# A change to a kernel

A Trainium2 kernel in raw Bass. Each change is traced through the code before it is run; then its result is given, and at the end why.

## The inputs

From the reference program:

~~~python
D_MODEL = 1024
BATCH = 1
SEQ = 512
DEPTH = 1
D_MIX = D_MODEL
ATTN_HEAD_DIM = 64
ATTN_HEADS = (D_MIX // 2) // ATTN_HEAD_DIM
ATTN_KV_HEADS = 2
ATTN_WIDTH = ATTN_HEADS * ATTN_HEAD_DIM
ATTN_KV_WIDTH = ATTN_KV_HEADS * ATTN_HEAD_DIM
WINDOW = 128
BLOCK = 128
ROPE_THETA = 10000.0
GLA_HEADS = 4
GLA_WIDTH = D_MIX - ATTN_WIDTH
GLA_DV = GLA_WIDTH // GLA_HEADS
GLA_DK = GLA_DV // 2
GLA_QK_WIDTH = GLA_HEADS * GLA_DK
GLA_GATE_RANK = 16
GLA_GATE_TAU = 16.0
GLA_CHUNK = 64
D_FF = 2816
PLE_DIM = 256
EPS = 1e-6
IN_SIZES = (ATTN_WIDTH, ATTN_KV_WIDTH, ATTN_KV_WIDTH,
            GLA_QK_WIDTH, GLA_QK_WIDTH, GLA_WIDTH, GLA_GATE_RANK, GLA_WIDTH)
D_IN = sum(IN_SIZES)
DEPTH_2 = 2
CHUNK = 64
Q_BLOCK = 128
ROPE_THETA_2 = 500000.0
ROPE_FRACTION = 4
NORM_EPS = 1e-6
N_MIXERS = 2
DIFF_HEAD_DIM = 64
DIFF_HEADS = D_MODEL // (2 * DIFF_HEAD_DIM)
DIFF_V_DIM = 2 * DIFF_HEAD_DIM
DSA_HEAD_DIM = 64
DSA_HEADS = D_MODEL // DSA_HEAD_DIM
DSA_Q_RANK = D_MODEL // 4
def setup_inputs(seed=0):
    out = dict(first_inputs(seed))
    for name, value in second_inputs(seed + 1).items():
        if name != "x":
            out[name + "_2"] = value
    return out
def setup_inputs(seed=0):
    import zlib
    import numpy as np
    out = dict(_drawn_inputs(seed))
    spreads = {}
    factors = {'q_norm': 7.131,
     'k_norm': 6.378,
     'attn_sinks': 7.237,
     'gla_b_gate': 2.745,
     'ple_gate_norm': 4.716,
     'norm_mix_2': 2.681,
     'norm_mlp_2': 2.733,
     'diff_q_norm_2': 5.074,
     'diff_k_norm_2': 5.011,
     'diff_lam_k1_2': 6.801,
     'diff_subln_2': 4.07,
     'dsa_cq_norm_2': 7.723,
     'dsa_q_norm_2': 8.0,
     'dsa_k_norm_2': 8.0}
    for name, (base, spread) in spreads.items():
        noise = np.random.default_rng([zlib.crc32(name.encode()), seed]).standard_normal(out[name].shape)
        drawn = base * np.exp(spread * noise) if base else spread * noise
        out[name] = __import__('jax').numpy.asarray(drawn.astype(out[name].dtype))
    for name, factor in factors.items():
        out[name] = (out[name] * factor).astype(out[name].dtype)
    return out
~~~

## The kernel

This version passes the check below. Parts that the changes do not touch are left out, as marked.

~~~python
from contextlib import ExitStack
import math
import numpy as np
import concourse.bass as bass
from concourse import mybir
F32 = mybir.dt.float32
F32R = mybir.dt.float32r
BF16 = mybir.dt.bfloat16
I32 = mybir.dt.int32
U8 = mybir.dt.uint8
ALU = mybir.AluOpType
ACT = mybir.ActivationFunctionType
AX = mybir.AxisListType
P = 128
D = 1024
S = 512
KT = D // P
NT = S // P
BC = 256
EPS = 1e-6
BIG = 1e30
HD = 64
# ... lines 23 to 26 left out
TOPK = 128
LAM_INIT = 0.8 - 0.6 * math.exp(0.0)
LEVELS = [64, 32, 16, 8, 4, 2, 1]
# ... lines 30 to 36 stand in the diff
G_ROWS = 87
NORM_GAIN = [G_FFN1, G_MIX, G_FFN2, G_PLEG, G_MIX0, G_MLP0, G_MIX1, G_MLP1]
def constants():
# ... lines 40 to 42 left out
    sel = np.zeros((P, 3, 46), np.float32)
# ... lines 44 to 61 left out
    qi, kj = p[:, None], np.arange(2 * P)[None]
# ... lines 63 to 77 left out
    at, n = {}, 0
# ... lines 79 to 96 left out
def program(nc, io, out):
    at = plan()
    NB = at["end"]
    ctx = ExitStack()
    with ctx:
        def sb(name, shape, dt=F32):
            return ctx.enter_context(nc.sbuf_tensor(name, shape, dt))
        sems = {}
        def sem(name):
            if name not in sems:
                sems[name] = ctx.enter_context(nc.semaphore(name))
            return sems[name]
# ... lines 109 to 115 left out
        KB = KT * S * 4
# ... lines 117 to 124 left out
        xg2_hi, xg2_lo, h2_hi, h2_lo, free_x2, free_h2 = h_hi, h_lo, xg_hi, xg_lo, free_h, free_x
        level = alias("level", [P, 8, P], U8, 2 * KB + 14 * S * 4)
        wgu = alias("wgu", [16, 256], F32, 2 * KB + 15 * S * 4)
        rstd = alias("rstd", [P, S], F32, 4 * KB)
        rstd_tok = sb("rstd_tok", [P, NT])
        buf_a = sb("buf_a", [P, 2, S])
        buf_b = sb("buf_b", [P, 2, S])
        buf_c = sb("buf_c", [P, 2, S])
        buf_d_at = nc.sbuf_base() if callable(nc.sbuf_base) else nc.sbuf_base
        buf_d = sb("buf_d", [P, 2, S])
        ssq = alias("ssq", [P, S], F32, 4 * KB + S * 4)
        sq = alias("sq", [P, 2, S], F32, 4 * KB + 2 * S * 4)
# ... lines 137 to 139 left out
        rs_sq = sb("rs_sq", [P, P])
# ... lines 141 to 148 left out
        gcol = sb("gcol", [P, 8])
        ident = sb("ident", [P, P])
        ident_bf = sb("ident_bf", [P, P], BF16)
        sel = sb("sel", [P, 3, 46])
# ... lines 153 to 155 left out
        mask_bf = sb("mask_bf", [P, 5 * P], BF16)
        mean = sb("mean", [P, P])
# ... lines 158 to 163 stand in the diff
        def use(name, kind, v=0):
            if name in ("a2", "a3"):
                per = {"_oc": KT, "_hi": 0}.get(kind, KT * NT)
                return sem("pairs" + kind), v + (per if name == "a3" else 0)
            users = {"_hi": ("gla", "sub", "cq"), "_rot": ("gq",), "_sin": ("gq",), "_cos": ("gq",),
                     "_out": ("gq", "gla", "sub", "cq")}.get(kind, tuple(TILES))
# ... lines 170 to 176 stand in the diff
            return sem(f"rope_back{r % 2}"), 32 * (r // 2 + 1)
        def rows(w, k0, nk):
            return w[P * k0:P * (k0 + nk), :].rearrange("(k p) f -> p k f", p=P)
        def wait_lo(e, c, j=0):
            e.wait_ge(sem("lo_done"), 2 * j + (c + 1))
        def load(e, c, j, src, nk=KT, cols=BC):
            if c >= 2 or not isinstance(j, int):
                e.wait_ge(sem("lo_done"), 2 * j + (c - 1))
            dst = w_raw[:, c % 2, :].rearrange("p (k f) -> p k f", f=BC)[:, 0:nk, 0:cols]
            e.dma_start(dst, src).then_inc(sem(f"landed{c % 2}"), 16)
# ... lines 187 to 190 left out
        def hi(e, c, j=0):
            if c >= NB:
                return
            e.wait_ge(sem(f"landed{c % 2}"), 16 * j + 16 * (c // 2 + 1))
            if c >= 2:
                e.wait_ge(sem("pe_blk"), 2 * j + (c - 1))
            n = used(c)
            e.activation(w_hi[:, c % 2, 0:n], w_raw[:, c % 2, 0:n], ACT.Copy).then_inc(sem("hi_done"), 1)
        def lo(e, c, j=0):
            if c >= NB:
                return
            e.wait_ge(sem("hi_done"), 2 * j + (c + 1))
            n = used(c)
            e.tensor_tensor(w_lo[:, c % 2, 0:n], w_raw[:, c % 2, 0:n], w_hi[:, c % 2, 0:n].bitcast(F32),
                            ALU.subtract).then_inc(sem("lo_done"), 1)
        def two(c, m):
            return bank[2 * (c % 2) + m]
        def pair_bank(c, t):
            return two(c, t % 2)
# ... lines 210 to 223 left out
        k2 = arena[:, 0:4096].rearrange("p (k t) -> p k t", t=S)
        v2 = arena[:, 4096:8192].rearrange("p (n f) -> p n f", n=NT)
        q2 = free_h2[:, 0:KT, :]
        qi = arena[:, 8192:10240].rearrange("p (k t) -> p k t", t=S)
        ki = arena[:, 10240:10752]
# ... lines 229 to 235 stand in the diff
        cross_of = cross_at.rearrange("p (m h t) i -> p m h (t i)", m=2, h=2)
# ... lines 237 to 255 left out
        first_mask, band_mask, chunk_mask = mask_bf[:, 0:512], mask_bf[:, 256:512], mask_bf[:, 512:640]
# ... lines 257 to 259 left out
        GN = {
            "gq": dict(tiles=[(aq[:, t, :], t, t, gcol[:, 0:1]) for t in range(4)] + [(ak, 4, 4, gains[:, G_KN:G_KN + 1])],
                       pairs=[aq[:, 0:2, :], aq[:, 2:4, :], ak.unsqueeze(1)], sel=0),
            "dq": dict(tiles=[(q2[:, t, :], q2[:, t, :], t, gcol[:, 1:2]) for t in range(KT)], sel=0,
                       pairs=[q2[:, 2 * i:2 * i + 2, :] for i in range(4)]),
            "dk": dict(tiles=[(k2[:, t, :], k2[:, t, :], t, gains[:, G_DK:G_DK + 1]) for t in range(KT)], sel=0,
                       pairs=[k2[:, 2 * i:2 * i + 2, :] for i in range(4)]),
# ... lines 267 to 274 stand in the diff
                        pairs=[q2[:, 2 * i:2 * i + 2, :] for i in range(4)]),
# ... lines 276 to 281 stand in the diff
        def spread_bank(i):
# ... lines 283 to 292 left out
        def _(sp):
# ... lines 294 to 363 left out
                    sp.wait_ge(sem("pe_blk"), at["mix"])
# ... lines 365 to 376 left out
            sp.wait_ge(sem("pe_blk"), at["wout1"] + 1)
# ... lines 378 to 380 left out
            def load_proj():
                c = at["proj"]
                sp.wait_ge(sem("lo_done"), c - 1)
                sp.dma_start(w_raw[:, c % 2, :].rearrange("p (k f) -> p k f", k=2),
                             rows(io["ple_w_proj"][0], 0, 2)).then_inc(sem(f"landed{c % 2}"), 16)
# ... lines 386 to 392 stand in the diff
                    sp.dma_start(buf_a[HD * h:HD * h + HD, r % 2, :],
                                 z[HD * h:HD * h + 16, 4 * i:4 * i + 4, :]).then_inc(packed(r)[0], 16)
            def scatter(r, z, i):
                sp.wait_ge(sem("rope_sum"), r + 1)
                for h in range(2):
                    sp.dma_start(z[HD * h:HD * h + 16, 4 * i:4 * i + 4, :],
                                 buf_b[HD * h:HD * h + HD, r % 2, :]).then_inc(turned_back(r)[0], 16)
# ... lines 400 to 429 left out
            sp.wait_ge(sem("evac"), c + 4)
            for h in range(2):
                sp.dma_start(buf_a[HD * h:HD * h + HD, 0, :], qi[HD * h:HD * h + 16, 0:4, :]).then_inc(packed(PACK["qi"])[0], 16)
# ... lines 433 to 457 stand in the diff
            y = arena[:, 0:4096].rearrange("p (n d) -> p n d", n=NT)
# ... lines 459 to 463 left out
        def _(pe):
            def mm(out, lhsT, rhs, start=True, stop=True):
                return pe.matmul(out, lhsT, rhs, start=start, stop=stop)
# ... lines 467 to 473 left out
                    pe.wait_ge(sem("evac"), 2 * j + (c - 1))
# ... lines 475 to 485 left out
                        last.then_inc(sem("pe_blk"), 1)
# ... lines 487 to 497 left out
                        last.then_inc(sem("pe_blk"), 1)
# ... lines 499 to 513 left out
            def ffn(name, groups, p, gated, between=None, before_down=None):
                for g, tiles in enumerate(groups):
# ... lines 516 to 532 left out
                    if between and g < 2:
                        between(g)
            def gn_stat(name, i):
                d = GN[name]
                pe.wait_ge(*use(name, "_sq", i + 1))
                if i == 0 and use(name, "_rms")[1]:
                    pe.wait_ge(*use(name, "_rms"))
                for j in range(d["pairs"][i].shape[1]):
                    idx = d["tiles"][2 * i + j][2]
                    first, final = 2 * i + j == 0, 2 * i + j == len(d["tiles"]) - 1
# ... lines 543 to 552 left out
                idx = GN[name]["tiles"][i][2]
# ... lines 554 to 565 left out
            def rope_turn(r):
                pe.wait_ge(*packed(r))
                if r:
                    pe.wait_ge(sem("rope_sin"), r)
                mm(bank[5], rot[:], buf_a[:, r % 2, :]).then_inc(sem("rope_rot"), 1)
# ... lines 571 to 604 left out
            pe.wait_ge(sem("evac"), c + 4)
# ... lines 606 to 660 left out
            pe.wait_ge(sem("evac"), c + 10)
# ... lines 662 to 737 left out
            def wout(name, p, waits, first=0):
                for i in range(first, 4):
                    blk(at[name] + i, a=hidden(p), waits=waits if i == 0 else {})
# ... lines 741 to 756 left out
            last.then_inc(sem("pe_blk"), 1)
            wout1_half(1, range(4, KT)).then_inc(sem("pe_blk"), 1)
# ... lines 759 to 816 left out
            tok_blk(c + 8, after=lambda t: gn_stat("dk", 3) if t == 1 else None, a=xg(4))
# ... lines 818 to 843 stand in the diff
                    last.then_inc(use(name, "_s")[0], 1)
                def transposes(u):
                    g, n = units[u]
                    pe.wait_ge(*use(name, "_prob", u + 1))
# ... lines 848 to 853 stand in the diff
                                                    free_x2[:, 2 * (u % 3) + cc, J * P:(J + 1) * P], ident[:])
# ... lines 855 to 861 left out
                def values(u):
                    g, n = units[u]
# ... lines 864 to 869 stand in the diff
                                dst = bank[6 + u // NT % 2][HD * cc:HD * cc + HD, u % NT * P:(u % NT + 1) * P]
                                v = v2[:, J, (2 * g + cc) * HD:(2 * g + cc + 1) * HD]
                            else:
# ... lines 873 to 880 stand in the diff
# ... lines 881 to 884 left out
            pe.wait_ge(sem("evac"), c + 12)
            pe.wait_ge(sem("rope_sin"), 4)
# ... lines 887 to 907 left out
                       ki[hs, 0:(n + 1) * P]).then_inc(sem("dots"), 1)
# ... lines 909 to 913 left out
                        pe.wait_ge(sem("up_copied"), (0 if n_tiles == 4 else 3) + t - 1)
# ... lines 915 to 918 left out
                    last.then_inc(sem("up_mm") if t < n_tiles - 1 else sem("pe_blk"), 1)
# ... lines 920 to 922 left out
                pe.wait_ge(sem("evac"), c + 3)
# ... lines 924 to 926 left out
            def in_k1(k):
# ... lines 928 to 933 left out
                if k == 5:
                    gn_stat("sk", 0)
# ... lines 936 to 971 stand in the diff
            blk(c + 2, a=xg(6), ms=(0,), after=lambda k: gn_step("cq", k - 5) if k in (5, 6) else None)
            up(c + 3, 4, 2 * BC, after=lambda t: gn_stat("kx", 0) if t == 1 else None)
# ... lines 974 to 976 left out
            up(c + 7, KT, 4 * BC, after=in_uq)
# ... lines 978 to 987 stand in the diff
# ... lines 988 to 995 left out
        def _(act):
            def a(out_, in_, f, **kw):
                return act.activation(out_, in_, f, **kw)
# ... lines 999 to 1018 left out
                        act.wait_ge(sem("evac"), 2 * j + (c + 1))
# ... lines 1020 to 1045 left out
                            act.wait_ge(sem("evac"), c + i + 1)
# ... lines 1047 to 1053 left out
            def gn_square(name, i):
                src = GN[name]["pairs"][i]
                if name != "sub" and use(name, "_msq", i)[1]:
                    act.wait_ge(*use(name, "_msq", i))
                a(squares(name, i)[:, 0:src.shape[1], :], src, ACT.Square).then_inc(use(name, "_sq")[0], 1)
            def gn_rms(name):
                act.wait_ge(*use(name, "_msq", len(GN[name]["pairs"])))
                if use(name, "_rs")[1]:
                    act.wait_ge(*use(name, "_rs"))
                a(rs_sq[:], bank[4][:, 0:P], ACT.Sqrt, bias=eps[:]).then_inc(use(name, "_rms")[0], 1)
            def gn_split(name, dst):
                for i, (z, o, idx, g) in enumerate(GN[name]["tiles"]):
# ... lines 1066 to 1105 left out
                    act.wait_ge(sem("evac"), c + i + 1)
# ... lines 1107 to 1156 left out
            act.wait_ge(sem("evac"), at["mix"] + 10)
# ... lines 1158 to 1166 left out
            def wout(name, p):
                c = at[name]
                for i in range(4):
                    act.wait_ge(sem("evac"), c + i + 1)
                    fin(p, 2 * i)
                    fin(p, 2 * i + 1)
                    hi(act, c + 2 + i)
# ... lines 1174 to 1185 left out
                            act.wait_ge(sem("pe_blk"), c + 1)
# ... lines 1187 to 1200 left out
                act.wait_ge(sem("evac"), c + i + 1)
# ... lines 1202 to 1211 left out
                    act.wait_ge(sem("evac"), c + i + 1)
# ... lines 1213 to 1215 left out
            def pairs_attention(name, dsa):
                units = MASK_UNITS if dsa else PAIR_UNITS
                def exp(u):
                    w, so = (units[u][1] + 1) * P, 8 * (u % 4)
                    act.wait_ge(*use(name, "_m", u + 1))
# ... lines 1221 to 1227 stand in the diff
                    w = (units[u][1] + 1) * P
# ... lines 1229 to 1233 left out
                    else:
                        last = a(free_x2[:, 8 + 2 * (u % 2), 0:w], bank[4 + u % 2][:, 0:w], ACT.Copy)
                    last.then_inc(use(name, "_ptc")[0], 1)
# ... lines 1237 to 1243 stand in the diff
                        a(q2[:, g, :], bank[6 + g % 2], ACT.Copy).then_inc(use(name, "_oc")[0], 1)
                        if g % 2:
                            act.wait_ge(*use(name, "_oc", g + 1))
                            gn_square("sub", g // 2)
                exp(0)
                exp(1)
                for u, (g, n) in enumerate(units):
                    ptc(u)
                    if u + 2 < len(units):
# ... lines 1253 to 1261 stand in the diff
            wout("wout2", 5)
# ... lines 1263 to 1265 left out
            def relus(n, heads=range(8)):
                for hh in heads:
                    u, w = 8 * (n - 1) + hh, (n + 1) * P
                    act.wait_ge(sem("dots"), u + 1)
                    if u >= 2:
                        act.wait_ge(sem("dot_acc"), u - 1)
                    a(buf_c[:, u % 2, 0:w], bank[6 + u % 2][:, 0:w], ACT.Relu).then_inc(sem("dot_relu"), 1)
# ... lines 1273 to 1275 left out
                        act.wait_ge(sem("up_mm"), done + t + 1)
                    else:
                        act.wait_ge(sem("pe_blk"), b + 1)
                    a(dst[:, t, :], pair_bank(b, t), ACT.Copy).then_inc(sem("up_copied") if t < n - 1 else sem("evac"), 1)
                    if between:
                        between(t)
            def v_copies(b, f0):
                act.wait_ge(sem("pe_blk"), b + 1)
                for t in range(NT):
                    last = a(v2[:, t, f0:f0 + BC], two(b, t // 2)[:, (t % 2) * BC:(t % 2 + 1) * BC], ACT.Copy,
                             scale=rstd_tok[:, t:t + 1])
                last.then_inc(sem("evac"), 1)
            hi(act, c + 2)
            act.wait_ge(sem("evac"), c + 1)
# ... lines 1290 to 1294 left out
            act.wait_ge(sem("evac"), c + 3)
# ... lines 1296 to 1300 left out
            act.wait_ge(sem("evac"), c + 5)
# ... lines 1302 to 1325 stand in the diff
            for u in range(1, 2 * NT, 2):
# ... lines 1327 to 1329 left out
                a(arena[:, n * D + b * S:n * D + b * S + S], bank[4 + u % 4], ACT.Copy).then_inc(sem("y_copied"), 1)
        @block.vector
        def _(dve):
            chain = [0]
            def link(ins):
                chain[0] += 1
                ins.then_inc(sem("dve_chain"), 1)
                dve.wait_ge(sem("dve_chain"), chain[0])
            def tt(o, x, y, op):
                return dve.tensor_tensor(o, x, y, op)
# ... lines 1340 to 1355 left out
                dve.wait_ge(sem("pe_blk"), 2 * j + (c + 1))
                for m in ms:
                    last = tt(dst[:, m, :], two(c, m), rstd[:], ALU.mult)
                last.then_inc(sem("evac"), 1)
            def evac_tok(c, dst, f0):
                dve.wait_ge(sem("pe_blk"), c + 1)
# ... lines 1362 to 1364 left out
                last.then_inc(sem("evac"), 1)
            def residual(c, i, scale, p_next):
                dve.wait_ge(sem("pe_blk"), c + i + 1)
# ... lines 1368 to 1370 left out
                last.then_inc(sem("evac"), 1)
# ... lines 1372 to 1386 left out
                        dve.wait_ge(sem("evac"), 2 * j + (c + 2))
# ... lines 1388 to 1398 left out
                            dve.wait_ge(sem("evac"), 2 * j + (c + s_ + 1))
# ... lines 1400 to 1422 left out
            def gn_rsqrt(name):
                dve.wait_ge(*use(name, "_rms", 1))
                link(dve.reciprocal(rs_sq[:], rs_sq[:]))
                for n in range(NT):
                    last = dve.tensor_copy(rs_wide[0:16, n * P:(n + 1) * P], rs_sq[32 * n:32 * n + 16, :])
                link(last)
                link(dve.tensor_copy(rs_hi[:], rs_wide))
                tt(rs_lo[:], rs_wide, rs_hi[:].bitcast(F32), ALU.subtract).then_inc(use(name, "_rs")[0], 1)
            def gn_scale(name, i):
                z, o, idx, g = GN[name]["tiles"][i]
# ... lines 1433 to 1453 left out
            def rope(r):
                dve.wait_ge(sem("rope_rot"), r + 1)
                if r >= 2:
                    dve.wait_ge(*turned_back(r - 2))
                tt(buf_b[:, r % 2, :], bank[5], sin_t[:], ALU.mult).then_inc(sem("rope_sin"), 1)
                dve.wait_ge(sem("rope_sin"), r + 1)
                dve.wait_ge(sem("rope_cos"), r + 1)
                tt(buf_b[:, r % 2, :], buf_b[:, r % 2, :], buf_a[:, r % 2, :], ALU.add).then_inc(sem("rope_sum"), 1)
# ... lines 1462 to 1464 left out
                tiles = GN[name]["tiles"]
# ... lines 1466 to 1534 left out
            dve.wait_ge(sem("pe_blk"), c + 3)
# ... lines 1536 to 1538 left out
            last.then_inc(sem("evac"), 1)
            lo(dve, c + 4)
            dve.wait_ge(sem("pe_blk"), c + 4)
            tt(glr, two(c + 3, 0)[0:16, :], rstd[0:16, :], ALU.mult).then_inc(sem("evac"), 1)
# ... lines 1543 to 1729 left out
            for i in range(4):
                evac_tok(c + 8 + i, v2, i * BC)
                lo(dve, c + 10 + i)
                for t in (range(4), range(4, 8), (), ())[i]:
# ... lines 1734 to 1746 stand in the diff
                    link(dve.reciprocal(sm[:, so + 4:so + 6], sm[:, so + 2:so + 4]))
                    p0, p1 = (free_x2[:, 2 * (u % 3) + cc, 0:w] for cc in range(2))
                    if dsa:
                        ts(p0, p0, sm[:, so + 4:so + 5], None, ALU.mult)
                        ts(p1, p1, sm[:, so + 5:so + 6], None, ALU.mult).then_inc(use(name, "_prob")[0], 1)
                    else:
# ... lines 1753 to 1756 left out
                            dve.wait_ge(*use(name, "_t", u - 1))
# ... lines 1758 to 1768 stand in the diff
                    if u + 2 < len(units):
                        smax(u + 2)
                    if dsa and u % NT == 1 and u > NT:
                        out_tile(u // NT - 1)
# ... lines 1773 to 1779 stand in the diff
                residual(at["wout2"], i, 1.0, 5)
# ... lines 1781 to 1784 left out
            def index_sum(n, between=None):
                w = (n + 1) * P
                sc = index_score[n][:, 0:w]
                for hh in range(8):
                    u = 8 * (n - 1) + hh
                    dve.wait_ge(sem("dot_relu"), u + 1)
                    if hh == 0:
                        ts(sc, buf_c[:, u % 2, 0:w], widx[:, n, 0:1], None, ALU.mult).then_inc(sem("dot_acc"), 1)
                    else:
                        dve.wait_ge(sem("dot_acc"), u)
                        stt(sc, buf_c[:, u % 2, 0:w], widx[:, n, hh:hh + 1], sc, ALU.mult, ALU.add).then_inc(sem("dot_acc"), 1)
                    if between:
# ... lines 1797 to 1805 stand in the diff
                    dve.match_replace(sc, top8, sc, -3e38).then_inc(sem("taken"), 1)
                    dve.wait_ge(sem("taken"), turn)
            def mask(n):
                ts(kmask[:, n - 1, 0:(n + 1) * P], index_score[n][:, 0:(n + 1) * P], -2e38, -BIG, ALU.is_gt,
                   ALU.mult).then_inc(sem("kmask_done"), 1)
# ... lines 1811 to 1822 left out
            dve.tensor_scalar(widx, bank[7].rearrange("p (n f) -> p n f", f=P)[:, :, HD:HD + 8],
                              (8 ** -0.5) * (HD ** -0.5), None, ALU.mult).then_inc(sem("widx_read"), 1)
            rope(PACK["qi"])
            rope(PACK["kx"])
# ... lines 1827 to 1876 stand in the diff
                residual(at["wout3"], i, 1.0, 7)
# ... lines 1878 to 1922 left out
            pool.wait_ge(sem("pe_blk"), at["mix"] + 10)
# ... lines 1924 to 1948 left out
    arrays, io = {}, {}
# ... lines 1950 to 1952 left out
        io[name] = nc.dram_tensor("in_" + name, a.shape, mybir.dt.from_np(a.dtype), kind="ExternalInput").ap()
# ... lines 1954 to 1957 left out
~~~

## The check

Each version is built for the chip and then run in the instruction-level simulator with its race detector on. The run must end, and the outputs must be finite and agree with the reference within bounds. A version can fail by a data race, a semaphore race, a deadlock, NaN or inf, wrong values, a read of memory that it has not written, or a refusal by the build. The simulator fills memory that was never written with NaN and refuses most reads of bytes that still belong to an earlier tile. The race detector takes semaphore waits and drains, with what follows from them, as order. Queue order serves between TensorE's matmuls and transposes, except in the row-tile case below; on another engine it does not order a compute instruction's write after an earlier compute instruction's read, whatever the distance. It also counts as data races, when nothing orders them, two engines on one PSUM bank and 32-partition quadrant, reads included; two matmuls from different row tiles of one tiling mode into one bank and quadrant; and two Pool instructions in which different Q7 cores both read or both write the same 16 partitions, the cores being counted from each operand's start partition. A wait on an engine's compute instruction covers its earlier compute instructions. Most reads of SBUF or PSUM bytes last written under another tensor's name are refused, padding included.

## Change 1, to the kernel above

~~~diff
--- before.py
+++ after.py
@@ -30,7 +30,7 @@
 TWO_PI = 2 * math.pi
 ROUND = 1.5 * 2.0 ** 23
 PAIR_UNITS = [(g, n) for g in range(KT) for n in (3, 1, 2, 0)]
-MASK_UNITS = [(g, n) for n in range(NT) for g in range(KT)]
+MASK_UNITS = [(g, n) for n in range(1, NT) for g in range(KT)]
 G_FFN1, G_MIX, G_FFN2, G_PLEG, G_PLE, G_MIX0, G_MLP0, G_MIX1, G_MLP1 = range(0, 72, 8)
 G_QN, G_KN, G_GLA, G_DQ, G_DK, G_SUB, G_SQ, G_SK, G_CQ, G_BG, G_LQ, G_LK, G_SINK = (
     72, 73, 74, 75, 76, 77, 78, 79, 80, 82, 84, 85, 86)
@@ -158,6 +158,8 @@
         eps = sb("eps", [P, 1])
         one = sb("one", [P, 1])
         sm = sb("sm", [P, 96])
+        rs_q = sb("rs_q", [P, NT, 2 * KT])
+        sm0 = sb("sm0", [P, 6, 8])
         psum = ctx.enter_context(nc.psum_tensor("psum", [P, 8, S], F32))
         bank = [psum[:, i, :] for i in range(8)]
         TILES = {"gq": 5, "gla": 4, "dq": 8, "dk": 8, "sub": 8, "cq": 2, "kx": 1, "sk": 8, "sq": 8}
@@ -170,7 +172,7 @@
             each = {"_rms": lambda n: 1, "_rs": lambda n: 1, "_sq": lambda n: (TILES[n] + 1) // 2,
                     "_msq": lambda n: (TILES[n] + 1) // 2}.get(kind, TILES.get)
             return sem("norm" + kind), v + sum(each(n) for n in users[:users.index(name)])
-        PACK = {"dq": 0, "dk": 2, "qi": 4, "kx": 5, "sk": 6, "sq": 8}
+        PACK = {"dq": 0, "dk": 2, "qi": 4, "kx": 5, "sq": 6, "sk": 8}
         def packed(r):
             return sem(f"rope_in{r % 2}"), 32 * (r // 2 + 1) - (16 if r % 2 and r >= PACK["kx"] else 0)
         def turned_back(r):
@@ -229,7 +231,14 @@
         cq_hi, cq_lo = h2_lo[:, 0:2, :], h2_lo[:, 2:4, :]
         cq = free_h2[:, 0:2, :]
         kw = free_h2[:, 2, :]
-        index_score = [None, free_h2[:, 13, :], free_h2[:, 12, :], free_h2[:, 14, :]]
+        index_score = [None, free_h2[:, 13, :], free_h2[:, 12, :], rstd[:]]
+        p0 = [b[:, :, :] for b in (buf_c, buf_d)]
+        pt0 = [b[:, :, :] for b in (buf_a, buf_b)]
+        sq_sq = v2.rearrange("p n f -> p (n f)").rearrange("p (k t) -> p k t", t=S)
+        def bank0(h):
+            return psum[:, 6 - 2 * h:8 - 2 * h, :]
+        def heads8(v):
+            return v.rearrange("p c (g k) -> p (c g) k", k=P)
         emb_sum, emb_rms, pos_row = sig[:, 0, :], sig[:, 1, :], sig[0:1, 2, :]
         acc_at = free_x[:, 0:4, :].rearrange("p a (t i) -> p (a t) i", i=P)
         cross_at = free_x[:, 4:10, :].rearrange("p a (b i) -> p (a b) i", i=P)
@@ -267,8 +276,8 @@
             "kx": dict(tiles=[(kw, ki, 0, None)], pairs=[kw.unsqueeze(1)], sel=0),
             "sk": dict(tiles=[(k2[:, t, :], k2[:, t, :], t, gains[:, G_SK:G_SK + 1]) for t in range(KT)], sel=0,
                        pairs=[k2[:, 2 * i:2 * i + 2, :] for i in range(4)]),
-            "sq": dict(tiles=[(q2[:, t, :], q2[:, t, :], t, gcol[:, 2:3]) for t in range(KT)], sel=0,
-                       pairs=[q2[:, 2 * i:2 * i + 2, :] for i in range(4)]),
+            "sq": dict(tiles=[(None, None, t, None) for t in range(KT)], sel=0,
+                       pairs=[sq_sq[:, 2 * i:2 * i + 2, :] for i in range(4)]),
             "gla": dict(tiles=[(gla_o[:, t, :], 4 + t, t, None) for t in range(4)], sel=1,
                         pairs=[psum[:, 4 + 2 * i:6 + 2 * i, :] for i in range(2)]),
             "sub": dict(tiles=[(q2[:, t, :], t, t, gcol[:, 3:4]) for t in range(KT)], sel=1,
@@ -276,6 +285,8 @@
             "cq": dict(tiles=[(cq[:, t, :], t, 0, gains[:, G_CQ + t:G_CQ + t + 1]) for t in range(2)], sel=2, pairs=[cq]),
         }
         def squares(name, i):
+            if name == "sq":
+                return GN[name]["pairs"][i]
             return (buf_a, buf_b, buf_c, sq)[i] if name == "sub" else sq
         def scaled(name, i):
             return (buf_a, buf_b)[0 if name == "gq" else i // 2 % 2][:, i % 2, :]
@@ -386,7 +397,10 @@
             ffn("ffn2", GROUPS1, io["ffn2_w_gate"][0], io["ffn2_w_up"][0], io["ffn2_w_down"][0], between=load_proj)
             plain("gate", io["ple_w_gate"][0], 4)
             def gather(r, name, z, i):
-                sp.wait_ge(*use(name, "_nrm", 4 * i + 4))
+                if name == "sq":
+                    sp.wait_ge(*((sem("up_copied"), 7) if i == 0 else (sem("evac"), at["dsa"] + 8)))
+                else:
+                    sp.wait_ge(*use(name, "_nrm", 4 * i + 4))
                 if r >= 2:
                     sp.wait_ge(sem("rope_sum"), r - 1)
                 for h in range(2):
@@ -433,25 +447,28 @@
             sp.wait_ge(*use("kx", "_nrm", 1))
             sp.dma_start(buf_a[0:HD:4, 1, :], ki[0:16, :]).then_inc(packed(PACK["kx"])[0], 16)
             sp.dma_start(ki[HD + 16:P, :], ki[16:HD, :]).then_inc(sem("kswap"), 16)
+            load(sp, c + 6, 0, v[:, :, k0 + 3 * BC:k0 + 4 * BC])
             scatter(PACK["qi"], qi, 0)
-            load(sp, c + 6, 0, v[:, :, k0 + 3 * BC:k0 + 4 * BC])
             sp.wait_ge(sem("rope_sum"), PACK["kx"] + 1)
             for h in range(2):
                 sp.dma_start(ki[HD * h:HD * h + 16, :], buf_b[0:HD:4, 1, :]).then_inc(turned_back(PACK["kx"])[0], 16)
             load2(c + 7, io["dsa_w_uq_2"][0], 4 * BC)
-            for b in range(4):
+            def load_v(b):
                 load(sp, c + 8 + b, 0, v[:, :, v0 + b * BC:v0 + (b + 1) * BC])
-                if b == 2:
-                    gather(PACK["sk"], "sk", k2, 0)
+            load_v(0)
+            load_v(1)
+            gather(PACK["sq"], "sq", q2, 0)
+            load_v(2)
+            gather(PACK["sq"] + 1, "sq", q2, 1)
+            load_v(3)
+            scatter(PACK["sq"], q2, 0)
+            gather(PACK["sk"], "sk", k2, 0)
+            scatter(PACK["sq"] + 1, q2, 1)
             gather(PACK["sk"] + 1, "sk", k2, 1)
             scatter(PACK["sk"], k2, 0)
-            load(sp, c + 12, 0, rows(io["dsa_w_out_2"][0], 0, KT)[:, :, 0:BC])
             scatter(PACK["sk"] + 1, k2, 1)
-            gather(PACK["sq"], "sq", q2, 0)
-            load(sp, c + 13, 0, rows(io["dsa_w_out_2"][0], 0, KT)[:, :, BC:2 * BC])
-            gather(PACK["sq"] + 1, "sq", q2, 1)
-            scatter(PACK["sq"], q2, 0)
-            scatter(PACK["sq"] + 1, q2, 1)
+            for b in range(2):
+                load(sp, c + 12 + b, 0, rows(io["dsa_w_out_2"][0], 0, KT)[:, :, b * BC:(b + 1) * BC])
             plain("wout3", io["dsa_w_out_2"][0], 4, first=2)
             ffn("mlp1", GROUPS2, None, io["mlp_w1_2"][1], io["mlp_w2_2"][1])
             tok_out = out.rearrange("a (n p) d -> p (a n) d", p=P)
@@ -818,26 +835,28 @@
             tok_blk(c + 9, after=lambda t: gn_step("dk", t), a=xg(4))
             tok_blk(c + 10, after=lambda t: gn_step("dk", 4 + t), mid=lambda t: rope_turn(2) if t == 3 else None, a=xg(4))
             tok_blk(c + 11, mid=lambda t: rope_turn(3) if t == 3 else None, a=xg(4))
-            def pairs_attention(name, dsa):
+            def pairs_attention(name, dsa, early=False):
                 units = MASK_UNITS if dsa else PAIR_UNITS
+                def score_bank(u, cc):
+                    return bank[2 * ((u + dsa) % 2) + cc]
                 def scores(u):
                     g, n = units[u]
                     w = (n + 1) * P
                     if u >= 2:
                         pe.wait_ge(*use(name, "_exp", u - 1))
                     if dsa:
-                        if u in (0, 4):
-                            pe.wait_ge(*turned_back(PACK["sq"] + u // 4))
-                        if n and g == 0:
+                        if g == 0:
                             pe.wait_ge(sem("kmask_done"), n)
+                        if u < 2:
+                            pe.wait_ge(sem("evac"), c + 11 + u)
                     elif u in (0, 16):
                         pe.wait_ge(*turned_back(PACK["dk"] + u // 16))
                     for cc in range(2):
                         hs = slice(HD * cc, HD * cc + HD)
-                        mm(bank[2 * (u % 2) + cc][:, 0:w], q2[hs, g, n * P:(n + 1) * P], k2[hs, g, 0:w], True, False)
+                        mm(score_bank(u, cc)[:, 0:w], q2[hs, g, n * P:(n + 1) * P], k2[hs, g, 0:w], True, False)
                     for cc in range(2):
-                        dst = bank[2 * (u % 2) + cc]
-                        if dsa and n:
+                        dst = score_bank(u, cc)
+                        if dsa:
                             last = mm(dst[:, 0:w], ident_bf[:], kmask[:, n - 1, 0:w], False, True)
                         else:
                             last = mm(dst[:, n * P:w], ident_bf[:], chunk_mask, False, True)
@@ -848,6 +867,8 @@
                     if dsa:
                         if u >= 1:
                             pe.wait_ge(*use(name, "_ptc", u))
+                        else:
+                            pe.wait_ge(sem("n0_ptc"), 2)
                         for cc in range(2):
                             for J in range(n + 1):
                                 last = pe.transpose(bank[4 + cc][:, J * P:(J + 1) * P],
@@ -864,6 +885,8 @@
                     pe.wait_ge(*use(name, "_ptc", u + 1))
                     if u % NT == 0 and u >= 2 * NT:
                         pe.wait_ge(*use(name, "_oc", u // NT - 1))
+                    elif dsa and u % NT == 0:
+                        pe.wait_ge(sem("n0_oc"), u // NT + 1)
                     for J in range(n + 1):
                         for cc in range(2 if dsa else 1):
                             if dsa:
@@ -873,8 +896,14 @@
                                 dst, v = bank[6 + g % 2][:, n * P:(n + 1) * P], v2[:, J, g * P:(g + 1) * P]
                             last = mm(dst, v, free_x2[:, 8 + 2 * (u % 2) + cc, J * P:(J + 1) * P], J == 0, J == n)
                     last.then_inc(use(name, "_pv")[0], 1)
-                scores(0)
+                if early:
+                    scores(0)
+                    return
+                if not dsa:
+                    scores(0)
                 scores(1)
+                if dsa:
+                    first_values(1)
                 for u in range(len(units)):
                     if u + 2 < len(units):
                         scores(u + 2)
@@ -936,36 +965,77 @@
                 if k == 6:
                     rope_turn(PACK["kx"])
             def in_k2(k):
-                if k == 1:
-                    gn_stat("sk", 1)
                 if k == 2:
                     pe.wait_ge(sem("widx_read"), 1)
                 if 2 <= k < 6:
                     dots(1, (2 * k - 4, 2 * k - 3))
+                if k == 6:
+                    gn_stat("sk", 1)
             def in_k3(k):
-                if k < 4:
-                    dots(2, (2 * k, 2 * k + 1))
-                if k == 5:
+                if 1 <= k < 5:
+                    dots(2, (2 * k - 2, 2 * k - 1))
+                if k == 6:
                     gn_stat("sk", 2)
             def in_uq(t):
-                if 2 <= t < 6:
-                    dots(3, (2 * t - 4, 2 * t - 3))
-                if t == 6:
+                dots(3, (t,))
+                if t == 3:
                     gn_stat("sk", 3)
+            def first_scores(h):
+                pe.wait_ge(*turned_back(PACK["sk"] + h))
+                if h == 0:
+                    pe.wait_ge(*use("sk", "_nrm", 8))
+                else:
+                    pe.wait_ge(sem("rs_q"), 1)
+                    pe.wait_ge(sem("rope_sin"), PACK["sk"] + 2)
+                for cc in range(2):
+                    mm(bank0(h)[:, cc, :].rearrange("p (g k) -> p g k", k=P), ident_bf[:],
+                       chunk_mask.unsqueeze(1).to_broadcast([P, 4, P]), True, False)
+                for g in range(4):
+                    for cc in range(2):
+                        hs = slice(HD * cc, HD * cc + HD)
+                        last = mm(bank0(h)[:, cc, g * P:(g + 1) * P], q2[hs, 4 * h + g, 0:P], k2[hs, 4 * h + g, 0:P],
+                                  False, g == 3)
+                last.then_inc(sem("n0_s"), 1)
+            def first_transposes(h):
+                pe.wait_ge(sem("n0_prob"), h + 1)
+                for g in range(4):
+                    for cc in range(2):
+                        part = slice(g * P, (g + 1) * P)
+                        last = pe.transpose(bank0(h)[:, cc, part], p0[h][:, cc, part], ident[:])
+                last.then_inc(sem("n0_t"), 1)
+            def first_values(h):
+                pe.wait_ge(sem("n0_ptc"), h + 1)
+                pe.wait_ge(sem("evac"), c + 10 + 2 * h)
+                for g in range(4):
+                    for cc in range(2):
+                        head, part = 2 * (4 * h + g) + cc, slice(g * P, (g + 1) * P)
+                        last = mm(bank[6 + h][HD * cc:HD * cc + HD, part], v2[:, 0, head * HD:(head + 1) * HD],
+                                  pt0[h][:, cc, part])
+                last.then_inc(sem("n0_pv"), 1)
             def in_v(b, i):
                 j = 8 * b + i
-                if j in (2, 4, 6, 8):
-                    gn_step("sk", j - 2)
-                    gn_step("sk", j - 1)
+                if j in (0, 2, 4, 6):
+                    gn_step("sk", j)
+                    gn_step("sk", j + 1)
                 if j in (1, 3, 5, 7):
                     gn_stat("sq", j // 2)
-                if j in (10, 12):
-                    rope_turn(PACK["sk"] + (j - 10) // 2)
-                if j in (14, 16, 18, 20):
-                    gn_step("sq", j - 14)
-                    gn_step("sq", j - 13)
-                if j in (21, 25):
-                    rope_turn(PACK["sq"] + (j - 21) // 4)
+                if j in (1, 3):
+                    rope_turn(PACK["sq"] + j // 2)
+                if j in (7, 9):
+                    rope_turn(PACK["sk"] + (j - 7) // 2)
+                if j == 10:
+                    pe.wait_ge(*use("sq", "_rms", 1))
+                    pe.transpose(bank[4][:, P:2 * P], rs_sq[:], ident[:]).then_inc(sem("rs_t"), 1)
+                if j in (12, 14):
+                    first_scores((j - 12) // 2)
+                if j == 17:
+                    first_transposes(0)
+                if j == 20:
+                    first_values(0)
+                if j == 22:
+                    first_transposes(1)
+                if j == 28:
+                    pairs_attention("a3", True, early=True)
             blk(c, a=xg(6), waits=xg_waits(6))
             stats(6)
             blk(c + 1, a=xg(6), after=lambda k: gn_stat("cq", 0) if k == 6 else None)
@@ -978,10 +1048,8 @@
             for b in range(4):
                 tok_blk(c + 8 + b, a=xg(6), after=lambda t: in_v(b, 2 * t + 1), mid=lambda t: in_v(b, 2 * t))
             pe.wait_ge(sem("evac"), c + 12)
-            pe.wait_ge(*use("sq", "_nrm", 8))
-            pe.wait_ge(sem("rope_sin"), PACK["sq"] + 2)
             pairs_attention("a3", True)
-            wout("wout3", 7, {4 * i: [use("a3", "_oc", 7 + i)] for i in range(2)})
+            wout("wout3", 7, {4 * i: [use("a3", "_oc", 5 + i)] for i in range(2)})
             ffn("mlp1", GROUPS2, 7, False)
             pe.wait_ge(sem("evac"), NB)
             for n in range(NT):
@@ -1221,7 +1289,9 @@
                     if u >= 3:
                         act.wait_ge(*use(name, "_t", u - 2))
                     for cc in range(2):
-                        last = a(free_x2[:, 2 * (u % 3) + cc, 0:w], bank[2 * (u % 2) + cc][:, 0:w], ACT.Exp,
+                        g, n = units[u]
+                        last = a(free_x2[:, 2 * (u % 3) + cc, 0:w], bank[2 * ((u + dsa) % 2) + cc][:, 0:w], ACT.Exp,
+                                 scale=rs_q[:, n, 2 * g + cc:2 * g + cc + 1] if dsa else 1.0,
                                  bias=sm[:, so + cc:so + cc + 1], accum_out=sm[:, so + 2 + cc:so + 3 + cc])
                     last.then_inc(use(name, "_exp")[0], 1)
                 def ptc(u):
@@ -1237,7 +1307,7 @@
                 def out_tile(g):
                     act.wait_ge(*use(name, "_pv", 4 * (g + 1)))
                     if dsa:
-                        n, g0 = g // 2, 4 * (g % 2)
+                        n, g0 = 1 + g // 2, 4 * (g % 2)
                         a(h2_hi[:, g0:g0 + 4, n * P:(n + 1) * P], bank[6 + g % 2].rearrange("p (a q) -> p a q", q=P),
                           ACT.Copy).then_inc(use(name, "_hi")[0], 1)
                     else:
@@ -1253,9 +1323,13 @@
                         exp(u + 2)
                     if u % NT == 1 and u > NT:
                         out_tile(u // NT - 1)
+                    if dsa and u == 0:
+                        first_out(1)
+                    if dsa and u == 3:
+                        hi(act, at["dsa"] + 13)
                 if not dsa:
                     sqrt_table()
-                out_tile(KT - 1)
+                out_tile(len(units) // NT - 1)
             pairs_attention("a2", False)
             gn_rms("sub")
             gn_split("sub", h2_hi)
@@ -1302,24 +1376,58 @@
             gn_square("sk", 1)
             relus(1)
             hi(act, c + 7)
+            relus(2, (0, 1))
             act.wait_ge(sem("evac"), c + 6)
             gn_square("sk", 2)
-            relus(2)
-            hi(act, c + 8)
-            act.wait_ge(sem("evac"), c + 7)
-            gn_square("sk", 3)
-            up_copies(c + 7, KT, q2, 3, between=lambda t: relus(3, (2 * t - 6, 2 * t - 5)) if 3 <= t < 7 else None)
-            gn_rms("sk")
+            relus(2, range(2, 8))
+            def uq_tile(t):
+                if t < KT - 1:
+                    act.wait_ge(sem("up_mm"), 3 + t + 1)
+                else:
+                    act.wait_ge(sem("pe_blk"), c + 8)
+                a(q2[:, t, :], pair_bank(c + 7, t), ACT.Copy, scale=gcol[:, 2:3])
+                ins = a(sq_sq[:, t, :], pair_bank(c + 7, t), ACT.Square)
+                ins.then_inc(sem("up_copied") if t < KT - 1 else sem("evac"), 1)
+                relus(3, (t,))
+            for t in range(KT):
+                uq_tile(t)
+                if t == 1:
+                    act.wait_ge(sem("evac"), c + 7)
+                    gn_square("sk", 3)
+                if t == 3:
+                    hi(act, c + 8)
+                if t == 5:
+                    gn_rms("sk")
+            def first_exp(h):
+                act.wait_ge(sem("n0_m"), h + 1)
+                for cc in range(2):
+                    for g in range(4):
+                        i, part = 4 * cc + g, slice(g * P, (g + 1) * P)
+                        head = 2 * (4 * h + g) + cc
+                        last = a(p0[h][:, cc, part], bank0(h)[:, cc, part], ACT.Exp, scale=rs_q[:, 0, head:head + 1],
+                                 bias=sm0[:, 3 * h, i:i + 1], accum_out=sm0[:, 3 * h + 1, i:i + 1])
+                last.then_inc(sem("n0_exp"), 1)
+            def first_ptc(h):
+                act.wait_ge(sem("n0_t"), h + 1)
+                a(pt0[h], bank0(h), ACT.Copy).then_inc(sem("n0_ptc"), 1)
+            def first_out(h):
+                act.wait_ge(sem("n0_pv"), h + 1)
+                a(h2_hi[:, 4 * h:4 * h + 4, 0:P], bank[6 + h].rearrange("p (a q) -> p a q", q=P),
+                  ACT.Copy).then_inc(sem("n0_hi"), 1)
             hi(act, c + 9)
-            for i in range(4):
-                act.wait_ge(sem("evac"), c + 8)
-                gn_square("sq", i)
+            gn_rms("sq")
             v_copies(c + 8, 0)
             hi(act, c + 10)
-            gn_rms("sq")
-            for b in range(1, 4):
-                v_copies(c + 8 + b, b * BC)
-                hi(act, c + 10 + b)
+            first_exp(0)
+            v_copies(c + 9, BC)
+            hi(act, c + 11)
+            first_ptc(0)
+            first_exp(1)
+            first_out(0)
+            first_ptc(1)
+            v_copies(c + 10, 2 * BC)
+            hi(act, c + 12)
+            v_copies(c + 11, 3 * BC)
             pairs_attention("a3", True)
             wout("wout3", 7)
             ffn("mlp1", GROUPS2, 7, False, None)
@@ -1734,13 +1842,17 @@
                     gn_scale("dk", t)
                 if i in (1, 2):
                     rope(1 + i)
-            def pairs_attention(name, dsa, between=None):
+            def pairs_attention(name, dsa, between=None, early=False):
                 units = MASK_UNITS if dsa else PAIR_UNITS
                 def smax(u):
-                    w, so = (units[u][1] + 1) * P, 8 * (u % 4)
+                    g, n = units[u]
+                    w, so, b = (n + 1) * P, 8 * (u % 4), 2 * ((u + dsa) % 2)
                     dve.wait_ge(*use(name, "_s", u + 1))
-                    dve.tensor_reduce(sm[:, so:so + 2], psum[:, 2 * (u % 2):2 * (u % 2) + 2, 0:w], AX.X, ALU.max,
-                                      negate=True).then_inc(use(name, "_m")[0], 1)
+                    ins = dve.tensor_reduce(sm[:, so:so + 2], psum[:, b:b + 2, 0:w], AX.X, ALU.max, negate=True)
+                    if dsa:
+                        link(ins)
+                        ins = tt(sm[:, so:so + 2], sm[:, so:so + 2], rs_q[:, n, 2 * g:2 * g + 2], ALU.mult)
+                    ins.then_inc(use(name, "_m")[0], 1)
                 def norm(u):
                     w, so = (units[u][1] + 1) * P, 8 * (u % 4)
                     dve.wait_ge(*use(name, "_exp", u + 1))
@@ -1758,11 +1870,15 @@
                         stt(d, p1, sm[:, so + 5:so + 6], p0, ALU.mult, ALU.add).then_inc(use(name, "_prob")[0], 1)
                 def out_tile(g):
                     dve.wait_ge(*use(name, "_hi", g + 1))
-                    n, g0 = g // 2, 4 * (g % 2)
+                    n, g0 = 1 + g // 2, 4 * (g % 2)
                     part = slice(n * P, (n + 1) * P)
                     tt(h2_lo[:, g0:g0 + 4, part], bank[6 + g % 2].rearrange("p (a q) -> p a q", q=P),
                        h2_hi[:, g0:g0 + 4, part].bitcast(F32), ALU.subtract).then_inc(use(name, "_oc")[0], 1)
-                smax(0)
+                if early:
+                    smax(0)
+                    return
+                if not dsa:
+                    smax(0)
                 smax(1)
                 for u, (g, n) in enumerate(units):
                     norm(u)
@@ -1773,7 +1889,7 @@
                     if between:
                         between(u)
                 if dsa:
-                    out_tile(KT - 1)
+                    out_tile(len(units) // NT - 1)
             pairs_attention("a2", False)
             gn_split("sub", h2_hi, h2_lo)
             for i in range(4):
@@ -1797,9 +1913,11 @@
                         between(hh)
                 dve.wait_ge(sem("dot_acc"), 8 * n)
                 link(tt(sc[:, n * P:], sc[:, n * P:], chunk_mask, ALU.add))
-            def take(n, part):
+            took = {1: 0, 2: 0, 3: 0}
+            def take(n, rounds):
                 sc = index_score[n][:, 0:(n + 1) * P]
-                for j in part:
+                for j in range(took[n], min(took[n] + rounds, TOPK // 8)):
+                    took[n] = j + 1
                     turn = (n - 1) * (TOPK // 8) + j + 1
                     dve.max(top8, sc).then_inc(sem("top8"), 1)
                     dve.wait_ge(sem("top8"), turn)
@@ -1827,50 +1945,85 @@
             evac_scaled(c + 4, k2[:, 2:4, :])
             lo(dve, c + 6)
             index_sum(1)
-            take(1, range(0, 4))
+            take(1, 2)
             evac_scaled(c + 5, k2[:, 4:6, :])
             lo(dve, c + 7)
-            index_sum(2)
-            take(1, range(4, 9))
+            index_sum(2, between=lambda hh: take(1, 1) if hh in (3, 5) else None)
+            take(1, 3)
             evac_scaled(c + 6, k2[:, 6:8, :])
-            lo(dve, c + 8)
-            take(1, range(9, 11))
-            index_sum(3)
-            take(1, range(11, 16))
+            dve.wait_ge(sem("evac"), c + 7)
+            def in_sum3(hh):
+                if hh in (1, 2, 3, 5, 6):
+                    take(1, 1)
+                if hh == 4:
+                    lo(dve, c + 8)
+                if hh == 6:
+                    gn_rsqrt("sk")
+            index_sum(3, between=in_sum3)
+            gn_scale("sk", 0)
+            gn_scale("sk", 1)
+            take(1, 16)
             mask(1)
-            gn_rsqrt("sk")
             lo(dve, c + 9)
-            for i in range(4):
-                if i == 3:
-                    lo(dve, c + 10)
-                gn_scale("sk", 2 * i)
-                gn_scale("sk", 2 * i + 1)
-                take(2, (2 * i, 2 * i + 1))
-            gn_rsqrt("sq")
-            for i in range(2):
-                rope(PACK["sk"] + i)
-                take(2, (8 + 2 * i, 9 + 2 * i))
-            gn_scale("sq", 0)
-            gn_scale("sq", 1)
+            rope(PACK["sq"])
+            gn_scale("sk", 2)
+            gn_scale("sk", 3)
+            rope(PACK["sq"] + 1)
+            gn_scale("sk", 4)
+            gn_scale("sk", 5)
+            take(2, 1)
+            gn_scale("sk", 6)
+            gn_scale("sk", 7)
+            take(2, 1)
+            rope(PACK["sk"])
+            take(2, 1)
+            rope(PACK["sk"] + 1)
+            dve.wait_ge(sem("rs_t"), 1)
+            dve.reciprocal(rs_q[:], bank[4][:, P:2 * P].rearrange("p (n r) -> p n r", r=32)[:, :, 0:16]).then_inc(sem("rs_q"), 1)
+            lo(dve, c + 10)
+            take(2, 1)
+            def first_max(h):
+                dve.wait_ge(sem("n0_s"), h + 1)
+                if h == 0:
+                    dve.wait_ge(sem("rs_q"), 1)
+                m = sm0[:, 3 * h, :]
+                link(dve.tensor_reduce(m, heads8(bank0(h)), AX.X, ALU.max, negate=True))
+                rs = rs_q[:, 0, 8 * h:8 * h + 8].rearrange("p (g c) -> p c g", c=2)
+                m = m.rearrange("p (c g) -> p c g", c=2)
+                tt(m, m, rs, ALU.mult).then_inc(sem("n0_m"), 1)
+            def first_norm(h):
+                dve.wait_ge(sem("n0_exp"), h + 1)
+                r = sm0[:, 3 * h + 2, :]
+                link(dve.reciprocal(r, sm0[:, 3 * h + 1, :]))
+                tt(heads8(p0[h]), heads8(p0[h]), r.unsqueeze(2).to_broadcast([P, 8, P]), ALU.mult).then_inc(sem("n0_prob"), 1)
+            def first_lo(h):
+                dve.wait_ge(sem("n0_hi"), h + 1)
+                tt(h2_lo[:, 4 * h:4 * h + 4, 0:P], bank[6 + h].rearrange("p (a q) -> p a q", q=P),
+                   h2_hi[:, 4 * h:4 * h + 4, 0:P].bitcast(F32), ALU.subtract).then_inc(sem("n0_oc"), 1)
+            first_max(0)
+            take(2, 2)
+            first_norm(0)
+            first_max(1)
+            take(2, 2)
             lo(dve, c + 11)
-            take(2, (12,))
-            for i in (2, 4):
-                gn_scale("sq", i)
-                gn_scale("sq", i + 1)
-                take(2, ((13, 14), (15,))[i // 2 - 1])
+            take(2, 1)
+            first_norm(1)
+            first_lo(0)
+            take(2, 16)
             mask(2)
-            gn_scale("sq", 6)
-            gn_scale("sq", 7)
-            rope(PACK["sq"])
-            take(3, (0,))
             lo(dve, c + 12)
-            rope(PACK["sq"] + 1)
-            take(3, range(1, 7))
-            lo(dve, c + 13)
+            pairs_attention("a3", True, early=True)
+            take(3, 2)
             def top(u):
-                if u <= 8:
-                    take(3, (7 + u,))
-                if u == 8:
+                if u == 0:
+                    dve.wait_ge(sem("kmask_done"), 2)
+                    first_lo(1)
+                if u == 3:
+                    lo(dve, c + 13)
+                elif u <= 13:
+                    take(3, 2 if u == 13 else 1)
+                if u == 13:
+                    take(3, 16)
                     mask(3)
             pairs_attention("a3", True, between=top)
             for i in range(4):
~~~

### Trace

1. The diff, in order:
 - `MASK_UNITS` drops n = 0, leaving 24 units.
 - `rs_q` [P,4,16] and `sm0` [P,6,8] are added.
 - `PACK` swaps sq (now 6) and sk (now 8).
 - `index_score[3]` moves to `rstd`. `p0`/`pt0` name buf_c, buf_d, buf_a and buf_b. `sq_sq` is a view of `v2`. `bank0(h)` is banks 6,7 or 4,5.
 - `GN["sq"]` now has pairs in `sq_sq`, and `squares("sq", i)` returns them.
 - SP: `gather` for sq waits on `up_copied` or `evac`, and the loads, gathers and scatters are reordered.
 - PE: the attention bank parity changes, `early` is added, the dots and stats hooks move, and `first_scores`, `first_transposes` and `first_values` are new.
 - ACT: `exp` is scaled by `rs_q`, `uq_tile` replaces `up_copies`, the four `gn_square("sq", i)` calls are removed, and `first_exp`, `first_ptc` and `first_out` are new.
 - DVE: `smax` multiplies by `rs_q`, `take` counts its own rounds, `gn_rsqrt("sq")` and `gn_scale("sq")` are removed, and `first_max`, `first_norm` and `first_lo` are new.

2. Rope counts after the swap. `packed(5)` is 96 - 16 = 80 on rope_in1. `packed(6)` is 128 on rope_in0 and `packed(7)` is 128 - 16 = 112 on rope_in1. `packed(8)` is 160 and `packed(9)` is 144. SP issues gathers 6, 7, 8, 9, two increments of 16 each, and PE turns sq first, then sk. DVE runs `rope(PACK["sq"])`, sq+1, sk, sk+1. The numbers agree.

3. The sq gather. Can SP read q2 before ACT writes it? Part 0 waits `up_copied` >= 7. The earlier `up` call (c+3, 4 tiles) leaves 3, and `uq_tile` adds one per tile, so 7 is reached at t = 3, which covers q2 tiles 0..3. The increment sits on the Square that follows the Copy, and a wait on an engine's compute instruction covers its earlier compute instructions. Part 1 waits `evac` >= c+8, given by t = 7. Closed.

4. `rstd` as score storage. `index_sum(3)` writes it after `evac_scaled(c + 6)`, the last printed DVE reader, and after `dve.wait_ge(sem("evac"), c + 7)`. The new reader and writer are both DVE, with the `dot_acc` waits between them. The printed uq copies use `gcol[:, 2:3]`, not `rstd`. No printed reader remains beside it.

5. The up block c+7 by hand.
 - At t = 0, PE issues the tile and then dots(3,(0,)). ACT waits `up_mm` >= 4, copies, squares, adds to `up_copied`, and relus head 0.
 - At t = 1, ACT waits `evac` c+7, which DVE gives in `evac_scaled(c + 6)`, then runs `gn_square("sk", 3)`. PE has `gn_stat("sk", 3)` at t = 3.
 - At t = 5, `gn_rms("sk")` needs that stat, already issued.
 - For head 6, u = 22 and ACT waits `dot_acc` >= 21, which is DVE head 4. DVE `gn_rsqrt("sk")` comes after head 6 and waits only for the rms at t = 5.
 - DVE `lo(c + 8)` at head 4 waits `hi_done` c+9, given by `hi(act, c + 8)` at t = 3.
 No cycle appears here.

6. The sq statistics. The PE hook in c+8 now has `if j in (1, 3, 5, 7): gn_stat("sq", j // 2)`. `gn_stat` is untouched by the diff and opens with `pe.wait_ge(*use(name, "_sq", i + 1))`. Which instruction raises that semaphore for sq?

7. The value of the wait. `use` for `_sq` names the shared semaphore `norm_sq`, with users in TILES order and (TILES+1)//2 each: gq 3, gla 2, dq 4, dk 4, sub 4, cq 1, kx 1, sk 4. The sum is 23. So `gn_stat("sq", 0)` waits for 24 and `gn_stat("sq", 3)` for 27.

8. The increments. The printed producer is `gn_square`: `a(squares(name, i)..., ACT.Square).then_inc(use(name, "_sq")[0], 1)`. The old ACT code called it for i in 0..3 with "sq", and the diff deletes exactly those calls. The replacement is `ins = a(sq_sq[:, t, :], pair_bank(c + 7, t), ACT.Square)` followed by `ins.then_inc(sem("up_copied") if t < KT - 1 else sem("evac"), 1)`. It adds nothing to `norm_sq`. The added ACT, DVE, SP and PE lines were checked for another `_sq` increment: there is none. The added lines contain `gn_square("sk", 3)` only, the fourth of sk.

9. Could left-out lines supply the four? They are the same before and after. The passing version has the full 27 when each user's calls match its count, with sq's four among them. Removing four leaves 23. Supplying the lack from hidden code would need four surplus increments, which would have made the earlier waits for squares pass early. The printed counts give 23.

10. Consequence. PE finishes the t = 0 work of block c+8, reaches j = 1 and waits for `norm_sq` >= 24. `rope_turn(PACK["sq"])`, which follows it at j = 1, is never issued, nor is the last matmul of c+8, so `pe_blk` does not reach c+9. ACT, after `hi(act, c + 9)`, enters `gn_rms("sq")` and waits for `use("sq","_msq", 4)`, whose increments come from the stats PE has not issued. DVE stops in `rope(PACK["sq"])` on `rope_rot` >= 7. SP stops later on `rope_sum` or `lo_done`. No engine can raise `norm_sq`, so the stop holds on every schedule.

11. The rest, briefly.
 - `gn_rms("sq")` waits `_rs` only over the earlier users, so the removed `gn_rsqrt("sq")` leaves no lack. No remaining wait uses sq's `_nrm`.
 - `rs_q` is written by the DVE reciprocal from bank 4 after `rs_t`. `first_exp` reads it behind `n0_m`.
 - `first_scores` opens one group per bank with the broadcast mask matmul and then accumulates over it, a single opener per bank, as the Trainium skill on PSUM asks. These all lie behind the stop.
 - New space is 256 + 192 bytes per partition, which is small.

12. Weighing. The new accesses looked at in steps 3 to 5, which lie before the stop, are ordered by the waits there. The missing `norm_sq` increments stop PE on every schedule, ahead of the whole first-block attention. The forecast is a hang at `gn_stat("sq", 0)`.

Verdict before the run: it deadlocks (chance of passing: 4 in 100).

### Result

The version deadlocked.

~~~text
DeadlockException: Deadlock detected!
simulate(): machine quiescent with 10 timeline(s) still parked — deadlock:
  The program has branches, so an instruction said to be still to come may never run.
  Core 0: PE is stuck at I-7536 (EventSemaphore, just before kernel.py:483): norm_sq (Sem134) is 23 and must be >= 24. Everything found on this core that adds to it has run; ACT I-11272 (Activation, kernel.py:1066) is the last in program order.
  Core 0: SP is stuck at I-766 (DMACopy, kernel.py:412): rope_sum (Sem117) is 6 and must be >= 7. DVE I-13946 (TensorTensor, kernel.py:1447) would add 1, but comes 3 instructions after I-13942, where DVE is stuck; 3 more instructions would add to it.
  Core 0: PL is stuck at I-14925 (TensorTensor, kernel.py:2059): rope_rot (Sem166) is 6 and must be >= 7. PE I-7547 (Matmult, kernel.py:483) would add 1, but comes 10 instructions after I-7536, where PE is stuck; 3 more instructions would add to it.
  Core 0: DVE is stuck at I-13942 (EventSemaphore, just before kernel.py:1447): rope_rot (Sem166) is 6 and must be >= 7. PE I-7547 (Matmult, kernel.py:483) would add 1, but comes 10 instructions after I-7536, where PE is stuck; 3 more instructions would 
~~~

## Trying a fix

Steps 6 to 8 found this: the message stops PE with `norm_sq` at 23, needing 24, in `gn_stat("sq", 0)`. `uq_tile` must supply four increments, counted only after `gn_square("sk", 3)`, which follows tile 1. Squaring first leaves the Copy to raise `up_copied` or `evac`.

~~~diff
--- before.py
+++ after.py
@@ -1386,6 +1386,8 @@
                 else:
                     act.wait_ge(sem("pe_blk"), c + 8)
-                a(q2[:, t, :], pair_bank(c + 7, t), ACT.Copy, scale=gcol[:, 2:3])
-                ins = a(sq_sq[:, t, :], pair_bank(c + 7, t), ACT.Square)
+                square = a(sq_sq[:, t, :], pair_bank(c + 7, t), ACT.Square)
+                if t >= KT - 4:
+                    square.then_inc(use("sq", "_sq")[0], 1)
+                ins = a(q2[:, t, :], pair_bank(c + 7, t), ACT.Copy, scale=gcol[:, 2:3])
                 ins.then_inc(sem("up_copied") if t < KT - 1 else sem("evac"), 1)
                 relus(3, (t,))
~~~

Squares 4 to 7 raise `norm_sq` to 24 through 27, and increment i + 1 follows tiles 2i and 2i + 1. The fourth sk square keeps 23 for itself, so `gn_stat("sk", 3)` does not pass early. The Copy's increment covers both reads of the bank. No space is added. The main risk is a second fault in the first-block attention, which never ran: its PSUM groups, bank parity or reused buffers. That keeps the chance moderate. Chance of passing: 66 in 100.

The patched version passed the check.

The run confirms that four increments of `norm_sq` from tiles 4 to 7 end the hang; the patched version was not run on a chip. The patch cures the fault: increment i + 1 comes after the squares of tiles 2i and 2i + 1, and every wait on `norm_sq` keeps its count. The first signal comes at tile 4, though the first pair is squared by tile 1, but the sq stats stand in block c+8, behind the uq block. Nothing of the change is given up. Two edits were tried as one: the new order of Square and Copy was not tested alone. The main risk named in the forecast, a second fault in the first-block attention, did not show.

## Why change 1 failed

The rule comes from the code: a wait for a count needs every increment up to it, and on a shared semaphore whose waits take less than the total, as those on `norm_sq` do, each user's increments must also come in their turn. `gn_square("sq", i)` kept both before the change. Its four calls stood after `gn_square("sk", 3)`, and each raised the semaphore that `gn_stat` waits for.

A chip would be harmed too: no instruction in the failing version supplies the 24th increment. The Trainium skill's page on hangs names an unsatisfiable semaphore wait as a usual cause.

The trace in hindsight. The forecast was right. Steps 6 to 8 decided it: the wait of 24, the sum of 23 and the deleted producers.

Step 9 argued past left-out lines by inference. The message settles it: everything found that adds to `norm_sq` had run. Step 10 left SP's wait open between `rope_sum` and `lo_done`, and it is `rope_sum` >= 7. The orders closed in steps 3 to 5, and the accesses behind the stop in step 11, stand in the patched version, where the increment of step 3 has moved from the Square to the Copy.

To carry over. When a change replaces a helper that both computes and signals with inline instructions, list each semaphore the helper raised and check that every remaining waiter, here `gn_stat`, still gets its full count, and on a shared semaphore whose waits take less than the total, in its turn.
